# A change to a kernel

A Trainium2 kernel in raw Bass. Each change is traced through the code before it is run; then its result is given, and at the end why.

## The inputs

From the reference program:

~~~python
D_MODEL = 1024
BATCH = 1
SEQ = 256
DEPTH = 2
HEAD_DIM = 64
MLA_HEADS = D_MODEL // 2 // HEAD_DIM
MLA_NOPE = 64
MLA_ROPE = 32
MLA_QK = MLA_NOPE + MLA_ROPE
MLA_V = HEAD_DIM
Q_LORA = 3 * D_MODEL // 8
KV_LORA = D_MODEL // 4
ROPE_THETA = 10000.0
Q_BLOCK = 128
DIL_HEADS = D_MODEL // 2 // HEAD_DIM
DIL_HD = HEAD_DIM
DIL_PATTERNS = ((128, 1), (512, 4), (2048, 16))
DIL_Q_BLOCK = 64
N_BUCKETS = 32
MAX_DIST = 1024
MIX_WIDTH = MLA_HEADS * MLA_V + DIL_HEADS * DIL_HD
IN_SPLITS = (Q_LORA, KV_LORA, MLA_ROPE, DIL_HEADS * DIL_HD, DIL_HEADS * DIL_HD, DIL_HEADS * DIL_HD)
IN_WIDTH = sum(IN_SPLITS)
D_FF = 2816
CONV_W = 3
EPS = 1e-6
GRID_W = 64
CTX_LEN = 256
ATTN_W = D_MODEL // 2
N_Q_HEADS = ATTN_W // HEAD_DIM
N_KV_HEADS = max(1, N_Q_HEADS // 4)
GQA_GROUP = N_Q_HEADS // N_KV_HEADS
KV_W = N_KV_HEADS * HEAD_DIM
ROPE_AXIS_DIM = HEAD_DIM // 2
FOURIER_W = D_MODEL // 4
FOURIER_GROUPS = 4
FOURIER_GROUP_DIM = FOURIER_W // FOURIER_GROUPS
HYENA_BANDS = 16
def setup_inputs(seed=0):
    out = dict(first_inputs(seed))
    for name, value in second_inputs(seed + 1).items():
        if name != "x":
            out[name + "_2"] = value
    return out
def setup_inputs(seed=0):
    import zlib
    import numpy as np
    out = dict(_drawn_inputs(seed))
    spreads = {}
    factors = {'attn_norm': 7.655,
     'g_cq': 8.0,
     'g_ckv': 8.0,
     'g_mla_q': 8.0,
     'g_mla_k': 8.0,
     'g_dil_q': 8.0,
     'g_dil_k': 8.0,
     'conv_b': 5.238,
     'g_pre_mix_2': 3.54,
     'g_post_mix_2': 16.594,
     'g_post_ffn_2': 20.339,
     'g_q_2': 8.0,
     'g_k_2': 8.0,
     'b_hy_conv_2': 30.431,
     'hy_b1_2': 6.263,
     'hy_fr1_2': 8.0,
     'hy_b2_2': 4.174,
     'hy_fr2_2': 8.0,
     'b_ffn_conv_2': 7.129,
     'g_pre_ffn_2': 3.62}
    for name, (base, spread) in spreads.items():
        noise = np.random.default_rng([zlib.crc32(name.encode()), seed]).standard_normal(out[name].shape)
        drawn = base * np.exp(spread * noise) if base else spread * noise
        out[name] = jnp.asarray(drawn.astype(out[name].dtype))
    for name, factor in factors.items():
        out[name] = (out[name] * factor).astype(out[name].dtype)
    return out
~~~

## The kernel

This version passes the check below. Parts that the changes do not touch are left out, as marked.

~~~python
from contextlib import ExitStack
import numpy as np
import concourse.bass as bass
from concourse import mybir
F32 = mybir.dt.float32
I32 = mybir.dt.int32
FR = mybir.dt.float32r
ALU = mybir.AluOpType
ACT = mybir.ActivationFunctionType
AX_X = mybir.AxisListType.X
P = 128
SEQ, D, L = 256, 1024, 2
KD = D // P
NT = SEQ // P
HEADS, HD, MQK, ROPE = 8, 64, 96, 32
QL, KVL = 384, 256
# ... lines 17 to 33 left out
COLS = [("attn_norm", 16), ("ffn_norm", 16), ("g_cq", 6), ("g_ckv", 4), ("g_dil_q", 2), ("g_dil_k", 2),
# ... lines 35 to 38 left out
HALF = ("g_dil_q", "g_dil_k", "hy_b1_2", "hy_fr1_2", "hy_b2_2", "hy_fr2_2")
COL = {}
_at = 0
for _n, _r in COLS:
    COL[_n] = _at
    _at += _r
NCOLS = _at
NGRP = (NCOLS + P - 1) // P
def constants():
# ... lines 48 to 77 left out
    hot = np.zeros((33, 512))
    hot[buck, np.arange(512)] = 1.0
    cnt = (n <= 64) * 1 + ((n % 4 == 0) & (n <= 256)) * 1 + ((n % 16 == 0) & (n <= 1024)) * 1
    hot[32] = np.where(cnt > 0, np.log(np.maximum(cnt, 1)), -1e30)
# ... lines 82 to 89 left out
def build(nc, A, out, known):
    ctx = ExitStack()
    def sb(name, shape, dt=F32):
# ... lines 93 to 95 left out
    with ctx:
# ... lines 97 to 102 left out
        colp = sb("colp", [P, NGRP * P])
# ... lines 104 to 107 left out
        ss = sb("ss", [P, 64])
        rr = sb("rr", [P, 64])
# ... lines 110 to 115 left out
        posi = sb("posi", [P, 2], mybir.dt.int32)
        posf = sb("posf", [P, 2])
        csil = sb("csil", [P, 2, 8])
# ... lines 119 to 125 left out
        def w_at(off, *shape):
            n = int(np.prod(shape))
            v = W[:, off:off + n]
            names = "abcde"[:len(shape)]
            return v.rearrange("p (%s) -> p %s" % (" ".join(names), " ".join(names)),
                               **{c: s for c, s in zip(names[:-1], shape[:-1])}) if len(shape) > 1 else v
# ... lines 132 to 139 left out
        stage = w_at(8192, NGRP, P)
        toep = w_at(0, HEADS, TOEP)
        rcs = w_at(3072, 2, NT, 16)
# ... lines 143 to 176 left out
        V_full = sem("V_full")
        V_free = sem("V_free")
# ... lines 179 to 182 left out
        cond_silu = sem("cond_silu")
# ... lines 184 to 196 left out
        latent_norm = sem("latent_norm")
        mla_heads = sem("mla_heads")
        modulation_ready = sem("modulation_ready")
        ones_written = sem("ones_written")
# ... lines 201 to 203 left out
        rope_in = sem("rope_in")
        row_max = sem("row_max")
        rows_in = sem("rows_in")
        rows_normalised = sem("rows_normalised")
        silu_done = sem("silu_done")
        sine_arg = sem("sine_arg")
        sine_done = sem("sine_done")
        sum_of_squares = sem("sum_of_squares")
        table_in = sem("table_in")
        table_out = sem("table_out")
        table_spread = sem("table_spread")
        vector_step = sem("vector_step")
        x_in = sem("x_in")
# ... lines 217 to 236 left out
        def mark(cat, *key, by=1):
            count[cat] = count.get(cat, 0) + by
            marks[(cat,) + key] = count[cat]
            if cat in ("V_free", "S_free"):
                marks[(cat,) + key] = marks[("n", cat[0]) + key] + 1
            return by
        def at(cat, *key):
            return known.get((cat,) + key, 1)
        def bank(kind, *key):
            n = known.get(("n", kind) + key, 0)
            return (PSV if kind == "V" else PSS)[:, n % 4, :]
# ... lines 248 to 251 left out
        lat = view(S2, 3200, NT, QL + KVL)
# ... lines 253 to 260 left out
        def col(name, k, rows=P):
# ... lines 262 to 295 left out
        def add_ffn(wu, wd, ph):
            first_piece[ph, "up"] = len(pieces)
            for j in range(NJ):
                add_tiles(kt_cols(wu, j * P, P), kt_cols(wu, DFF + j * P, P))
            first_piece[ph, "down"] = len(pieces)
            for j in range(0, NJ, 2):
                r = wd[j * P:(j + 2) * P, :].rearrange("(k p) n -> p k n", p=P)
                halves = [(slice(k, k + 1), slice(0, D)) for k in range(2)]
                add_split(2, D, [(halves[k], r[:, k:k + 1, :]) for k in range(2)], halves)
        MOD1 = [{"start": [], "latent": [0], "heads": [1, 2], "ffn": [3, 4]},
                {"start": [5, 6], "latent": [7], "heads": [8, 9], "ffn": [10, 11]}]
        MOD2 = [{"start": [0, 1], "heads": [2], "ffn": [3, 4, 5, 6, 7], "end": [8, 9, 10, 11]},
                {"start": [], "heads": [], "ffn": [], "end": []}]
        def add_mod(l, cs):
            for c in cs:
                for h in range(2):
                    add_raw(A["w_mod_2"][l, h * D // 2:(h + 1) * D // 2, :], 512 * c, 512)
        for l in range(L):
            ph = ("b1", l)
            wi = A["w_in"][l]
            add_mod(0, MOD1[l]["start"])
# ... lines 317 to 320 left out
            add_mod(0, MOD1[l]["latent"])
            for c in range(2):
                add_raw(A["w_uq"][l], 384 * c, 384)
# ... lines 324 to 329 left out
        for l in range(L):
# ... lines 331 to 341 left out
            add_mod(1, MOD2[l]["ffn"])
            add_ffn(A["w_up_2"][l], A["w_down_2"][l], ph)
            add_mod(1, MOD2[l]["end"])
        def slot_view(i):
            kin, n, _ = chunks[i]
            return ring[:, i % SLOTS, 0:kin * n].rearrange("p (k n) -> p k n", k=kin)
        def piece_views(p):
            i, (ks, cs), _ = pieces[p]
            k, n = ks.stop - ks.start, cs.stop - cs.start
            hi, lo = (t[:, p % PIECES, 0:k * n].rearrange("p (k n) -> p k n", k=k) for t in (wH, wL))
            return slot_view(i)[:, ks, cs], hi, lo
        def same_section(p, q):
            while pieces[q][2] != pieces[p][2]:
                q -= 1
            return q
        relb = ones33[0:33, 0:HEADS]
        hot = w_at(12032, 512)[0:33, :]
        tabrow = w_at(17792, 512)[0:HEADS, :]
        invf = w_at(12544, 16)
        sarg = view(S2, 0, 2, NT, 16)
        sar2 = view(S2, 64, 2, NT, 16)
        sar3 = view(S2, 128, 2, NT, 16)
        bands = {0: view(xs[:, 2:4, :].rearrange("p a b -> p (a b)"), 0, 5, TOEP), 5: w_at(16512, 3, TOEP)}
        flip = w_at(17664, P)
        H0 = 5376
# ... lines 367 to 431 left out
        def _(pe):
# ... lines 433 to 436 left out
            def open_(kind, *key):
                n = nth[kind]
                nth[kind] += 1
                marks[("n", kind) + key] = n
                if n >= 4:
                    pe.wait_ge(FREE[kind], n - 3)
                return (PSV if kind == "V" else PSS)[:, n % 4, :]
            def mm(o, a, b, start=True, stop=True):
                return pe.matmul(o, a, b, start=start, stop=stop, skip_group_check=True)
# ... lines 446 to 568 left out
            def hyena_filter(l, part):
                ph = ("filter", l)
                hw1, hw2, hw3 = hws[l]
                if part == 0:
                    pe.wait_ge(block2_in, at("block2_in", "all"))
                    mm(open_("V", ph, "h1")[0:64, 0:SEQ], hw1, zt).then_inc(V_full, mark("V_full", ph, "h1"))
                if part == 1:
                    pe.wait_ge(sine_done, at("sine_done", ph, 1))
                    mm(open_("V", ph, "h2")[0:64, 0:SEQ], hw2, h1[0:64, :]).then_inc(V_full, mark("V_full", ph, "h2"))
                if part == 2:
                    pe.wait_ge(sine_done, at("sine_done", ph, 2))
                    for t in range(NT):
                        mm(open_("V", ph, "h3", t), h2[0:64, t * P:(t + 1) * P], hw3).then_inc(V_full, mark("V_full", ph, "h3", t))
# ... lines 582 to 592 left out
            def ffn(ph, ntok, tiles, act):
# ... lines 594 to 598 left out
                banks = [(t, h, "VS"[t % 2], open_("VS"[t % 2], ph, "down", t, h)) for t in tiles for h in range(2)]
# ... lines 600 to 604 left out
                    if j == NJ - 1:
                        ins.then_inc(FULL[kind], mark(kind + "_full", ph, "down", t, h))
            pe.wait_ge(ident_in, at("ident_in", "all"))
# ... lines 608 to 621 stand in the diff
                modulation(0, MOD1[l]["latent"])
                for kin, base, off in ((3, 0, 0), (2, 3, QL)):
                    for t in range(NT):
                        pe.wait_ge(latent_norm, at("latent_norm", ph, base, t))
                        transposes("VS"[t], (ph, "lat", base, t),
                                   [(lat[:, t, off + k * P:off + (k + 1) * P], slice(k * P, k * P + P)) for k in range(kin)])
                for base, kin, n in ((0, 3, 384), (3, 2, 512)):
                    pe.wait_ge(V_free, at("V_free", ph, "lat", base, 0))
                    pe.wait_ge(S_free, at("S_free", ph, "lat", base, 1))
                    for c in range(2):
                        if base == 0 or c == 0:
# ... lines 633 to 649 left out
                if l == 0:
                    pe.wait_ge(table_spread, at("table_spread", "all"))
                    for h in range(HEADS):
                        src = bands[0][:, h, :] if h < 5 else bands[5][:, h - 5, :]
                        mm(open_("V", "band", h)[:, 0:TOEP], flip, src).then_inc(V_full, mark("V_full", "band", h))
# ... lines 655 to 662 left out
                have_features(ph + ("ffn",), range(NT))
                ffn(ph, SEQ, range(NT), act1)
            for l in range(L):
# ... lines 666 to 669 left out
                def gate_rows(which):
                    for v in range(nt // 2):
                        pe.wait_ge(gate_diag, at("gate_diag", ph, which, v))
                        for h in range(2):
                            b = open_("V", ph, "gate", which, v, h)
# ... lines 675 to 683 stand in the diff
                for m in range(6):
                    tile_split(ntok, ph, "hy", m)
                wf = chunk()
                for s in range(nt // 2):
                    for t in range(NT):
                        pe.wait_ge(FREE["VS"[t]], at("VS"[t] + "_free", ph, "kvf", 2 * s + t))
                    for f in range(2):
                        b = open_("S", ph, "fl", s, f)
                        accum(b[:, :], [(ft[:, 2 * s + t, f * P:(f + 1) * P], foul[:, t, :]) for t in range(NT)], "S", (ph, "fl", s, f))
                    pe.wait_ge(S_free, at("S_free", ph, "fl", s, 1))
                    b = open_("S", ph, "fd", s)
# ... lines 695 to 734 left out
                modulation(1, MOD2[l]["ffn"])
                to_features(ph + ("ffn",), range(nt))
                gate_rows(1)
# ... lines 738 to 748 stand in the diff
                    if who == "pe":
                        sp.wait_ge(used, n)
                    else:
                        sp.wait_ge(piece_split, n)
                v = slot_view(i)
                for (ks, cs), src in parts:
                    sp.dma_start(v[:, ks, cs], src).then_inc(loaded[i % SLOTS], 16)
        def ffn_products(gp, ph, ntok, act):
            def product(j):
                gp.wait_ge(silu_done, at("silu_done", ph, j))
                if j == 0 and ph[0] == "b1":
# ... lines 760 to 781 left out
        def _(gp):
            def load(o, i, cat, *key):
                gp.dma_start(o, i).then_inc(SEM[cat], mark(cat, *key, by=16))
            gp.memset(ones[:, :], 1.0).then_inc(ones_written, mark("ones_written", "all"))
            gp.memset(ones33[:, :], 1.0).then_inc(ones_written, mark("ones_written", "all"))
            gp.memset(stage[:, NGRP - 1, :], 0.0).then_inc(ones_written, mark("ones_written", "all"))
            gp.wait_ge(ones_written, at("ones_written", "all"))
# ... lines 789 to 795 left out
            for l in range(L):
                if l:
                    gp.wait_ge(mla_heads, at("mla_heads", ("b1", l - 1)))
                for j, nm in enumerate(("g_mla_q", "g_mla_k")):
                    load(gq1[:, j, :], A[nm][l:l + 1, :].to_broadcast([P, MQK]), "gain1_in", l)
                if l == 0:
                    gp.wait_ge(V_free, at("V_free", "table"))
                    load(tab_dram, tabrow, "table_out", "all")
                    gp.wait_ge(table_out, at("table_out", "all"))
# ... lines 805 to 807 left out
                if l == L - 1:
                    gp.wait_ge(V_free, at("V_free", ("b1", l), "out", 1, 1))
# ... lines 810 to 815 left out
                    for t in range(NT):
                        load(xs[:, 2 + t, :], A["ctx_2"][0, t * P:(t + 1) * P, :], "block2_in", "all")
                    for f in range(L):
                        for j, nm in enumerate(("g_q_2", "g_k_2")):
                            load(gq2[:, f, j, :], A[nm][f:f + 1, :].to_broadcast([P, HD]), "block2_in", "all")
                ffn_products(gp, ("b1", l), SEQ, act1)
            for l in range(L):
                ffn_products(gp, ("b2", l), SEQ if l == L - 1 else 512, act2)
            gp.wait_ge(residual_updated, at("residual_updated", ("b2", L - 1), "ffn", 1))
            for t in range(NT):
                load(out[0, t * P:(t + 1) * P, :], xs[:, t, :], "out_stored", "all")
            gp.wait_ge(out_stored, at("out_stored", "all"))
# ... lines 828 to 834 stand in the diff
                return 1
            def told(cat, *key):
                by = mark(cat, *key)
                newest[0], newest[1] = SEM[cat], marks[(cat,) + key]
                return by
            def wrap(x, k, r):
                v.tensor_scalar(k, x, INV2PI, MAGIC, ALU.mult, ALU.add).then_inc(vector_step, step())
                v.wait_ge(vector_step, steps[0])
                v.tensor_scalar(k, k, MAGIC, None, ALU.subtract).then_inc(vector_step, step())
                v.wait_ge(vector_step, steps[0])
                src = x
                for c in (C1, C2, C3):
                    v.scalar_tensor_tensor(r, k, -c, src, ALU.mult, ALU.add).then_inc(vector_step, step())
                    v.wait_ge(vector_step, steps[0])
                    src = r
                return v.tensor_scalar(r, r, PI_IN, -PI_IN, ALU.min, ALU.max)
            def rms(dst, sums, n, scale=None):
                v.wait_ge(newest[0], newest[1])
                v.wait_ge(vector_step, steps[0])
                x, y, t = nwt[0:P, 0, 0:size(dst)], dst, nwt[0:P, 1, 0:size(dst)]
                if len(dst.shape) == 3:
                    x, t = (a.rearrange("p (t h) -> p t h", h=dst.shape[2]) for a in (x, t))
                v.tensor_scalar(x, sums, n * EPS, None, ALU.add).then_inc(vector_step, step())
                v.wait_ge(vector_step, steps[0])
                v.tensor_scalar(t.bitcast(I32), x.bitcast(I32), 1, None, ALU.logical_shift_right).then_inc(vector_step, step())
                v.wait_ge(vector_step, steps[0])
                v.tensor_scalar(y.bitcast(I32), t.bitcast(I32), -1.0, 1597463007.0, ALU.mult, ALU.add).then_inc(vector_step, step())
                v.wait_ge(vector_step, steps[0])
                for _ in range(3):
                    v.tensor_tensor(t, y, y, ALU.mult).then_inc(vector_step, step())
                    v.wait_ge(vector_step, steps[0])
                    v.scalar_tensor_tensor(t, t, -0.5, x, ALU.mult, ALU.mult).then_inc(vector_step, step())
                    v.wait_ge(vector_step, steps[0])
                    v.scalar_tensor_tensor(y, t, 1.5, y, ALU.add, ALU.mult).then_inc(vector_step, step())
                    v.wait_ge(vector_step, steps[0])
                if scale is not None:
                    v.tensor_scalar(dst, dst, scale, None, ALU.mult).then_inc(vector_step, step())
                    v.wait_ge(vector_step, steps[0])
# ... lines 873 to 881 left out
            def split_out(dst, src, cat, *key):
                k, c = dst
                v.tensor_copy(hH[:, k, c], src).then_inc(vector_step, step())
                v.wait_ge(vector_step, steps[0])
                return v.tensor_tensor(hL[:, k, c], src, hH[:, k, c].bitcast(F32), ALU.subtract).then_inc(SEM[cat], told(cat, *key))
            def to_features(ph, tiles, gain, shift=None, mod=(0, ()), before=None):
                tiles = list(tiles)
                for i in range(len(tiles) + 2):
                    if i < len(tiles):
                        t = tiles[i]
                        if before:
                            before(t)
# ... lines 894 to 899 stand in the diff
                        t = tiles[i - 1]
                        if i >= 3:
                            v.wait_ge(feat_split, at("feat_split", ph, tiles[i - 3]))
                        v.wait_ge(V_full, at("V_full", ph, "hT", t))
                        b = bank("V", ph, "hT", t)
                        for k in range(4):
                            o, src = raw_h[:, t % 2, k, :], b[:, k * P:(k + 1) * P]
                            if shift:
                                ins = v.tensor_scalar(o, src, gain(k, t), shift(k, t), ALU.mult, ALU.add)
                            else:
                                ins = v.tensor_scalar(o, src, gain(k, t), None, ALU.mult)
# ... lines 911 to 916 left out
            def add_down(ph):
                def add(t):
                    if t >= NT:
                        return
                    for h in range(2):
# ... lines 922 to 924 left out
                        v.tensor_tensor(x, x, b[:, :], ALU.add).then_inc(FREE["VS"[t]], told("VS"[t] + "_free", ph, "down", t, h))
                return add
            def attention(ph, units):
                n = len(units)
                for i in range(n + 4):
                    if i < n:
                        u = units[i]
                        g = u["nseg"]
                        if u["bias"] is not None:
# ... lines 934 to 939 left out
                            src = sc(i)
                        else:
                            v.wait_ge(S_full, at("S_full", ph, "score", i))
                            src = bank("S", ph, "score", i)
# ... lines 944 to 978 left out
                        v.tensor_copy(mrow[:, :], bank("V", "modrow", l, cs[i])[0:2, :]).then_inc(V_free, told("V_free", "modrow", l, cs[i]))
# ... lines 980 to 982 left out
                    v.tensor_tensor(modc[:, l, :, 4 * c:4 * c + 4], bank("V", "modcol", l, c)[:, 0:8].rearrange("p (m v) -> p v m", v=2),
                                    colp[:, m:m + 4].unsqueeze(1).to_broadcast([P, 2, 4]), ALU.add).then_inc(V_free, told("V_free", "modcol", l, c))
            def hyena_filter(l, part):
                ph = ("filter", l)
                if part < 2:
# ... lines 988 to 990 left out
                    v.tensor_scalar(ha[0:64, :], bank("V", ph, h)[0:64, 0:SEQ], col(bn, l, 64), col(fn, l, 64),
                                    ALU.add, ALU.mult).then_inc(V_free, told("V_free", ph, h))
                    v.wait_ge(V_free, at("V_free", ph, h))
                    wrap(ha[0:64, :], hk[0:64, :], ha[0:64, :]).then_inc(sine_arg, told("sine_arg", ph, part + 1))
                if part == 2:
                    v.wait_ge(block2_in, at("block2_in", "all"))
                    for t in range(NT):
                        v.wait_ge(V_full, at("V_full", ph, "h3", t))
                        v.tensor_tensor(hfil[:, t, :], bank("V", ph, "h3", t), decay[:, t, :], ALU.mult).then_inc(V_free, told("V_free", ph, "h3", t))
                    v.wait_ge(V_free, at("V_free", ph, "h3", 1))
                    v.tensor_tensor(hsum[:, :, :], hfil[:, :, 0:HYW], hfil[:, :, HYW:512], ALU.add).then_inc(vector_step, step())
                    v.tensor_tensor(hdif[:, :, :], hfil[:, :, 0:HYW], hfil[:, :, HYW:512], ALU.subtract).then_inc(vector_step, step())
# ... lines 1003 to 1013 left out
                        v.tensor_copy(KFL[l][:, f_, :, :], bank("V", ph, "KF", f_).rearrange("p (r c) -> p r c", r=2)).then_inc(V_free, told("V_free", ph, "KF", f_))
            def ffn_taps(ph, ntok, wname, l):
                for j in range(NJ):
# ... lines 1017 to 1019 left out
                    for g in range(2):
# ... lines 1021 to 1025 left out
                        taps(b[g], cbuf(2 * j + g)[:, 0:ntok], ntok, col(wname, l * 132 + u), None, True).then_inc(vector_step, step())
# ... lines 1027 to 1030 left out
                        taps(b[g], cbuf(2 * j + g)[:, 0:ntok], ntok, None, col(wname, l * 132 + 88 + u), False).then_inc(V_free, told("V_free", ph, "up", j, g))
            def rotate(x1, x2, c, s, tmp):
                v.tensor_tensor(tmp[0], x1, c, ALU.mult)
                v.tensor_tensor(tmp[1], x2, s, ALU.mult)
                v.tensor_tensor(tmp[2], x2, c, ALU.mult)
                v.tensor_tensor(tmp[3], x1, s, ALU.mult).then_inc(vector_step, step())
# ... lines 1037 to 1067 stand in the diff
                v.tensor_copy(lat[:, 0, 0:QL], b[:, 0:QL]).then_inc(V_free, told("V_free", ph, "in", 0, 0))
                splits_to(first_piece[ph, "in", 1] + 3)
                v.wait_ge(V_full, at("V_full", ph, "in", 1, 0))
                b = bank("V", ph, "in", 1, 0)
                v.tensor_copy(lat[:, 0, QL:QL + KVL], b[:, 0:KVL])
                v.tensor_copy(qk[:, 0, 8:16, 64:96], b[:, KVL:KVL + ROPE].unsqueeze(1).to_broadcast([P, 8, ROPE])).then_inc(V_free, told("V_free", ph, "in", 1, 0))
                for c in range(3):
                    splits_to(first_piece[ph, "in", 2 + c] + 3)
                    v.wait_ge(V_full, at("V_full", ph, "in", 2 + c, 0))
                    b = bank("V", ph, "in", 2 + c, 0)
# ... lines 1078 to 1089 stand in the diff
                    b = bank("V", ph, "lat", base, 0)
                    for k in range(kin):
                        ins = v.tensor_scalar(latT[:, base + k, 0:P], b[:, k * P:(k + 1) * P], col(nm, l * kin + k), None, ALU.mult)
                    ins.then_inc(V_free, told("V_free", ph, "lat", base, 0))
# ... lines 1094 to 1096 left out
                    v.tensor_copy(qk[:, 0, 4 * c:4 * c + 4, :], b[:, 0:384].rearrange("p (h d) -> p h d", h=4)).then_inc(V_free, told("V_free", ph, "lift", 0, c, 0))
# ... lines 1098 to 1101 left out
                    v.tensor_copy(vh[:, 0, 4 * c:4 * c + 4, :], bh[:, :, 64:128]).then_inc(V_free, told("V_free", ph, "lift", 3, c, 0))
                v.wait_ge(head_squares, at("head_squares", ph, "dil"))
                v.tensor_reduce(hr[:, 0:32].rearrange("p (k h) -> p k h", k=8), sqd.rearrange("p k (h d) -> p k h d", h=4),
                                    AX_X, ALU.add).then_inc(vector_step, step())
# ... lines 1106 to 1108 left out
                v.tensor_scalar(hk_, hk_, float(np.sqrt(HD)), None, ALU.mult).then_inc(vector_step, step())
# ... lines 1110 to 1114 left out
                v.wait_ge(newest[0], newest[1])
                v.wait_ge(vector_step, steps[0])
                v.tensor_reduce(hr[:, 0:32], sq_heads.rearrange("p (h d) -> p h d", h=32), AX_X, ALU.add).then_inc(vector_step, step())
                v.wait_ge(vector_step, steps[0])
                rms(hr[:, 0:32], hr[:, 0:32], MQK)
                v.tensor_scalar(hk_, hk_, float(np.sqrt(MQK)), None, ALU.mult).then_inc(vector_step, step())
                v.wait_ge(vector_step, steps[0])
                v.tensor_tensor(x, x, hr[:, 0:32].unsqueeze(2).to_broadcast([P, 32, MQK]), ALU.mult).then_inc(vector_step, step())
                v.wait_ge(vector_step, steps[0])
                v.wait_ge(gain1_in, at("gain1_in", l))
                for j in range(2):
                    x = qk[:, :, 8 * j:8 * j + 8, :]
                    v.tensor_tensor(x, x, gq1[:, j, :].unsqueeze(1).unsqueeze(1).to_broadcast([P, NT, 8, MQK]), ALU.mult).then_inc(vector_step, step())
                v.wait_ge(vector_step, steps[0])
                v.wait_ge(sine_done, at("sine_done", "rope"))
# ... lines 1130 to 1148 left out
                        v.tensor_copy(toep[:, h, :], bank("V", "band", h)[:, 0:TOEP]).then_inc(V_free, told("V_free", "band", h))
                attention(ph, units1)
                for c in range(2):
                    splits_to(first_piece[ph, "out", c] + 3, 0 if c else 2)
                    for t in range(NT if c == 0 else 0):
# ... lines 1154 to 1156 left out
                        v.tensor_tensor(x, x, b[:, :], ALU.add).then_inc(V_free, told("V_free", ph, "out", c, t))
                def add_out(t):
                    v.wait_ge(V_full, at("V_full", ph, "out", 1, t))
                    x = xs[:, t, 512:D]
                    v.tensor_tensor(x, x, bank("V", ph, "out", 1, t), ALU.add).then_inc(V_free, told("V_free", ph, "out", 1, t))
# ... lines 1162 to 1165 left out
            for l in range(L):
# ... lines 1167 to 1170 left out
                if l == 0:
                    v.wait_ge(block2_in, at("block2_in", "all"))
# ... lines 1173 to 1175 left out
                for w, (pre, post) in enumerate((("g_pre_mix_2", "g_post_mix_2"), ("g_pre_ffn_2", "g_post_ffn_2"))):
                    gcols = [colp[:, COL[n] + 8 * l:COL[n] + 8 * l + 8].unsqueeze(1).to_broadcast([P, 2, 8]) for n in (pre, post)]
                    v.scalar_tensor_tensor(modg[:, w, :, :], modc[:, l, :, 24 * w + 8:24 * w + 16], 1.0, gcols[0], ALU.add, ALU.mult).then_inc(vector_step, step())
                    v.tensor_tensor(gac[:, w, :, :], modc[:, l, :, 24 * w + 16:24 * w + 24], gcols[1], ALU.mult).then_inc(vector_step, step())
                v.wait_ge(vector_step, steps[0])
                v.tensor_copy(posf[:, 0:1], modg[:, 0, 0, 0:1]).then_inc(modulation_ready, told("modulation_ready", ph))
                v.wait_ge(vector_step, steps[0])
                def gate_rows(w):
                    for s in range(nt // 2):
                        if s:
                            v.wait_ge(V_full, at("V_full", ph, "gate", w, s - 1, 1))
                        for k in range(KD):
                            ins = v.tensor_scalar(diag[:, k, :], ident[:, :], gac[:, w, s, k:k + 1], None, ALU.mult)
                        ins.then_inc(gate_diag, told("gate_diag", ph, w, s))
                        for h in range(2):
                            v.wait_ge(V_full, at("V_full", ph, "gate", w, s, h))
                            b = bank("V", ph, "gate", w, s, h)
                            v.tensor_copy(gg[:, s, h * 512:(h + 1) * 512], b[:, :]).then_inc(V_free, told("V_free", ph, "gate", w, s, h))
                def post(stage_, tiles):
                    for t in tiles:
                        v.wait_ge(sum_of_squares, at("sum_of_squares", ph, "post", stage_, t))
                        rms(rr[:, 4 + t:5 + t], ss[:, 4 + t:5 + t], D, SQD)
# ... lines 1198 to 1206 stand in the diff
                    b = bank("V", ph, "q", t)
                    v.tensor_copy(bqk[:, t, 0:8, :].rearrange("p (j g) d -> p g j d", g=2),
                                       b[:, :].rearrange("p (g j d) -> p g j d", g=2, d=HD)).then_inc(V_free, told("V_free", ph, "q", t))
# ... lines 1210 to 1218 left out
                for m in range(6):
# ... lines 1220 to 1224 left out
                    taps(b, c, ntok, col("w_hy_conv_2", 18 * l + m), None, True).then_inc(vector_step, step())
# ... lines 1226 to 1233 left out
                for t0, t1, h0, h1_ in parts:
                    n, nh = t1 - t0, h1_ - h0
                    h_ = hr[:, 0:40].rearrange("p (t h) -> p t h", t=4)[:, t0:t1, h0:h1_]
                    v.tensor_reduce(h_, sqb[:, t0:t1, h0:h1_, :], AX_X, ALU.add).then_inc(vector_step, step())
# ... lines 1238 to 1240 left out
                    v.tensor_scalar(hk_, hk_, float(np.sqrt(HD)), None, ALU.mult).then_inc(vector_step, step())
                    v.wait_ge(vector_step, steps[0])
                    x = bqk[:, t0:t1, h0:h1_, :]
                    v.tensor_tensor(x, x, h_.unsqueeze(3).to_broadcast([P, n, nh, HD]), ALU.mult).then_inc(vector_step, step())
                    v.wait_ge(vector_step, steps[0])
                    for j, hs in ((0, (0, 8)), (1, (8, 10))):
                        if hs[0] >= h0:
                            x = bqk[:, t0:t1, hs[0]:hs[1], :]
                            v.tensor_tensor(x, x, gq2[:, l, j, :].unsqueeze(1).unsqueeze(1).to_broadcast([P, n, hs[1] - hs[0], HD]), ALU.mult).then_inc(vector_step, step())
# ... lines 1250 to 1268 left out
                    v.tensor_copy(uT.rearrange("p t c -> p (t c)"), b[:, :]).then_inc(V_free, told("V_free", ph, "uT", s))
# ... lines 1270 to 1298 left out
                    v.tensor_copy(bqT[:, 0:4, t * P:(t + 1) * P], b[:, :].rearrange("p (k n) -> p k n", k=4)).then_inc(V_free, told("V_free", ph, "bqT", t))
# ... lines 1300 to 1306 left out
                            v.tensor_copy(mixo[:, t, c * 512:(c + 1) * 512], b[:, :]).then_inc(V_free, told("V_free", ph, "out", c, t))
# ... lines 1308 to 1319 left out
                        v.tensor_copy(mixo[:, t, h * 512:(h + 1) * 512], b[:, :]).then_inc(V_free, told("V_free", ph, "down", t, h))
# ... lines 1321 to 1324 left out
        def _(ac):
# ... lines 1326 to 1363 left out
            def attention(ph, units):
                n = len(units)
                for i in range(n + 2):
                    if i < n:
# ... lines 1368 to 1371 left out
                        src = sc(i)
                        if u["bias"] is None:
                            ac.wait_ge(S_full, at("S_full", ph, "score", i))
                            src = bank("S", ph, "score", i)
# ... lines 1376 to 1390 left out
            def ffn_centre(ph, ntok, wname, bname, l):
                for j in range(NJ + 1):
                    if ph == ("b1", L - 1) and j - 1 in FILTER_AT:
                        f, part = FILTER_AT[j - 1]
                        if part < 2:
                            ac.wait_ge(sine_arg, at("sine_arg", ("filter", f), part + 1))
                            ac.activation((h1, h2)[part][0:64, :], ha[0:64, :], ACT.Sin).then_inc(sine_done, mark("sine_done", ("filter", f), part + 1))
# ... lines 1398 to 1408 left out
                            ac.activation(cbuf(2 * j + g)[:, 0:ntok], b[:, 0:ntok], ACT.Identity,
                                              scale=col(wname, l * 132 + 44 + u), bias=col(bname, l * 44 + u)).then_inc(centre_tap, mark("centre_tap", ph, j, g))
                    if j >= 1:
# ... lines 1412 to 1443 stand in the diff
                copy(lat[:, 1, 0:QL], b[:, 0:QL]).then_inc(S_free, mark("S_free", ph, "in", 0, 1))
                splits_to(first_piece[ph, "in", 1] + 3)
                ac.wait_ge(S_full, at("S_full", ph, "in", 1, 1))
                b = bank("S", ph, "in", 1, 1)
                copy(lat[:, 1, QL:QL + KVL], b[:, 0:KVL])
# ... lines 1449 to 1455 left out
                for base, off, n in ((0, 0, QL), (3, QL, KVL)):
                    for t in range(NT):
                        ac.wait_ge(FREE["VS"[t]], at("VS"[t] + "_free", ph, "in", 1 if base else 0, t))
# ... lines 1459 to 1462 left out
                for kin, base, nm in ((3, 0, "g_cq"), (2, 3, "g_ckv")):
                    ac.wait_ge(S_full, at("S_full", ph, "lat", base, 1))
# ... lines 1465 to 1467 left out
                    ins.then_inc(S_free, mark("S_free", ph, "lat", base, 1))
# ... lines 1469 to 1581 left out
def kernel(**inputs):
# ... lines 1583 to 1588 left out
    for _ in range(2):
        nc = _bacc.Bacc("TRN2", target_bir_lowering=False, num_devices=1)
        A = {n[3:]: nc.dram_tensor(n, a.shape, mybir.dt.from_np(a.dtype), kind="ExternalInput").ap() for n, a in arrays.items()}
# ... lines 1592 to 1595 left out
~~~

## The check

Each version is built for the chip and then run in the instruction-level simulator with its race detector on. The run must end, and the outputs must be finite and agree with the reference within bounds. A version can fail by a data race, a semaphore race, a deadlock, NaN or inf, wrong values, a read of memory that it has not written, or a refusal by the build. The simulator fills memory that was never written with NaN and refuses most reads of bytes that still belong to an earlier tile. The race detector takes semaphore waits and drains, with what follows from them, as order. Queue order serves between TensorE's matmuls and transposes, except in the row-tile case below; on another engine it does not order a compute instruction's write after an earlier compute instruction's read, whatever the distance. It also counts as data races, when nothing orders them, two engines on one PSUM bank and 32-partition quadrant, reads included; two matmuls from different row tiles of one tiling mode into one bank and quadrant; and two Pool instructions in which different Q7 cores both read or both write the same 16 partitions, the cores being counted from each operand's start partition. A wait on an engine's compute instruction covers its earlier compute instructions. Most reads of SBUF or PSUM bytes last written under another tensor's name are refused, padding included.

## Change 1, to the kernel above

~~~diff
--- before.py
+++ after.py
@@ -608,14 +608,15 @@
             pe.wait_ge(rows_in, at("rows_in", "all"))
             for g in range(0, NGRP, 4):
                 transposes("V", ("cols", g), [(stage[:, g + k, :], slice(k * P, k * P + P)) for k in range(min(4, NGRP - g))])
-            pe.wait_ge(table_in, at("table_in", "all"))
-            pe.wait_ge(ones_written, at("ones_written", "all"))
-            ins = mm(open_("V", "table")[0:HEADS, 0:512], relb, hot)
-            ins.then_inc(V_full, mark("V_full", "table"))
             for l in range(L):
                 ph = ("b1", l)
                 modulation(0, MOD1[l]["start"])
                 to_features(ph + ("mix",), range(NT))
+                if l == 0:
+                    pe.wait_ge(table_in, at("table_in", "all"))
+                    pe.wait_ge(ones_written, at("ones_written", "all"))
+                    ins = mm(open_("V", "table")[0:HEADS, 0:512], relb, hot)
+                    ins.then_inc(V_full, mark("V_full", "table"))
                 have_features(ph + ("mix",), range(NT))
                 for i, n in enumerate((QL, KVL + ROPE, 512, 512, 512)):
                     project_split(range(NT), [n] * NT, (ph, "in", i))
@@ -675,9 +676,9 @@
                             for k in range(4):
                                 ins = mm(b[:, k * P:(k + 1) * P], ones[:, :], diag[:, 4 * h + k, :])
                             ins.then_inc(V_full, mark("V_full", ph, "gate", which, v, h))
-                gate_rows(0)
                 modulation(1, MOD2[l]["start"])
                 to_features(ph + ("mix",), range(4))
+                gate_rows(0)
                 have_features(ph + ("mix",), range(4))
                 project_split(range(nt), [512] * nt, (ph, "q"))
                 project_split(range(4), [512] * nt + [256] * (4 - nt), (ph, "kvf"))
@@ -738,11 +739,28 @@
                 have_features(ph + ("ffn",), range(nt))
                 ffn(ph, ntok, range(nt), act2)
                 modulation(1, MOD2[l]["end"])
+        def parameter_rows(eng, half):
+            eng.wait_ge(ones_written, at("ones_written", "all"))
+            n = 0
+            for name, rows in COLS:
+                dims = " ".join("abc"[:len(A[name].shape)])
+                w = 64 if name in HALF else P
+                src = A[name].rearrange(f"{dims} -> ({dims})").rearrange("(r n) -> r n", n=w)
+                r = 0
+                while r < rows:
+                    g, p0 = divmod(COL[name] + r, P)
+                    k = min(rows - r, P - p0)
+                    for c in range(0, P, w):
+                        n += 1
+                        if n % 2 == half:
+                            eng.dma_start(stage[p0:p0 + k, g, c:c + w], src[r:r + k, :]).then_inc(rows_in, mark("rows_in", "all", by=16))
+                    r += k
         @block.sync
         def _(sp):
             sp.dma_start(xs[:, 0, :], A["x"][0, 0:P, :]).then_inc(x_in, mark("x_in", "all", by=16))
             sp.dma_start(xs[:, 1, :], A["x"][0, P:SEQ, :]).then_inc(x_in, mark("x_in", "all", by=16))
             sp.dma_start(ident[:, :], A["k_ident"]).then_inc(ident_in, mark("ident_in", "all", by=16))
+            parameter_rows(sp, 0)
             for i, (kin, n, parts) in enumerate(chunks):
                 if i >= SLOTS:
                     who, n = freed[i - SLOTS]
@@ -828,7 +846,7 @@
         @block.vector
         def _(v):
             steps = [0]
-            newest = [V_free, 1]
+            newest = [x_in, at("x_in", "all")]
             def step():
                 steps[0] += 1
                 mark("vector_step", steps[0])
@@ -894,6 +912,8 @@
                         v.wait_ge(sum_of_squares, at("sum_of_squares", ph, t))
                         rms(rr[:, t:t + 1], ss[:, t:t + 1], D)
                         v.tensor_scalar(xn[:, t % 2, :], xs[:, t, :], rr[:, t:t + 1], SQD, ALU.mult, ALU.mult).then_inc(rows_normalised, told("rows_normalised", ph, t))
+                    if i == 1 and ph == ("b1", 0, "mix"):
+                        columns()
                     if i == 1:
                         modulation(*mod)
                     if 1 <= i <= len(tiles):
@@ -1037,31 +1057,35 @@
                 v.wait_ge(vector_step, steps[0])
                 v.tensor_tensor(x1, tmp[0], tmp[1], ALU.subtract).then_inc(vector_step, step())
                 return v.tensor_tensor(x2, tmp[2], tmp[3], ALU.add)
-            for g in range(0, NGRP, 4):
-                n = min(4, NGRP - g) * P
-                v.wait_ge(V_full, at("V_full", "cols", g))
-                v.tensor_copy(colp[:, g * P:g * P + n], bank("V", "cols", g)[:, 0:n]).then_inc(V_free, told("V_free", "cols", g))
-            v.wait_ge(V_full, at("V_full", "table"))
-            v.tensor_copy(tabrow, bank("V", "table")[0:HEADS, :]).then_inc(V_free, told("V_free", "table"))
-            v.wait_ge(rope_in, at("rope_in", "all"))
-            v.tensor_copy(posf[:, :], posi[:, :]).then_inc(vector_step, step())
-            v.wait_ge(vector_step, steps[0])
-            for t in range(NT):
-                v.tensor_scalar(sar2[:, 0, t, :], invf, posf[:, t:t + 1], None, ALU.mult).then_inc(vector_step, step())
-            v.wait_ge(vector_step, steps[0])
-            f = "p a b -> p (a b)"
-            wrap(sar2[:, 0, :, :].rearrange(f), sar3[:, 0, :, :].rearrange(f), sarg[:, 1, :, :].rearrange(f)).then_inc(vector_step, step())
-            v.wait_ge(vector_step, steps[0])
-            v.tensor_scalar(sarg[:, 0, :, :], sarg[:, 1, :, :], 0.5, None, ALU.mult).then_inc(sine_arg, told("sine_arg", "rope"))
-            v.wait_ge(sine_done, at("sine_done", "rope"))
-            v.tensor_tensor(rcs[:, 0, :, :], rcs[:, 0, :, :], rcs[:, 0, :, :], ALU.mult).then_inc(vector_step, step())
-            v.wait_ge(vector_step, steps[0])
-            v.tensor_scalar(rcs[:, 0, :, :], rcs[:, 0, :, :], -2.0, 1.0, ALU.mult, ALU.add).then_inc(vector_step, step())
+            def columns(*_):
+                for g in range(0, NGRP, 4):
+                    n = min(4, NGRP - g) * P
+                    v.wait_ge(V_full, at("V_full", "cols", g))
+                    v.tensor_copy(colp[:, g * P:g * P + n], bank("V", "cols", g)[:, 0:n]).then_inc(V_free, told("V_free", "cols", g))
+            def table_and_angles():
+                v.wait_ge(V_full, at("V_full", "table"))
+                v.tensor_copy(tabrow, bank("V", "table")[0:HEADS, :]).then_inc(V_free, told("V_free", "table"))
+                v.wait_ge(rope_in, at("rope_in", "all"))
+                v.tensor_copy(posf[:, :], posi[:, :]).then_inc(vector_step, step())
+                v.wait_ge(vector_step, steps[0])
+                for t in range(NT):
+                    v.tensor_scalar(sar2[:, 0, t, :], invf, posf[:, t:t + 1], None, ALU.mult).then_inc(vector_step, step())
+                v.wait_ge(vector_step, steps[0])
+                f = "p a b -> p (a b)"
+                wrap(sar2[:, 0, :, :].rearrange(f), sar3[:, 0, :, :].rearrange(f), sarg[:, 1, :, :].rearrange(f)).then_inc(vector_step, step())
+                v.wait_ge(vector_step, steps[0])
+                v.tensor_scalar(sarg[:, 0, :, :], sarg[:, 1, :, :], 0.5, None, ALU.mult).then_inc(sine_arg, told("sine_arg", "rope"))
+                v.wait_ge(sine_done, at("sine_done", "rope"))
+                v.tensor_tensor(rcs[:, 0, :, :], rcs[:, 0, :, :], rcs[:, 0, :, :], ALU.mult).then_inc(vector_step, step())
+                v.wait_ge(vector_step, steps[0])
+                v.tensor_scalar(rcs[:, 0, :, :], rcs[:, 0, :, :], -2.0, 1.0, ALU.mult, ALU.add).then_inc(vector_step, step())
             v.wait_ge(x_in, at("x_in", "all"))
             for l in range(L):
                 ph = ("b1", l)
                 to_features(ph + ("mix",), range(NT), lambda k, t: col("attn_norm", l * 8 + k), mod=(0, MOD1[l]["start"]),
                             before=add_down(("b1", l - 1)) if l else None)
+                if l == 0:
+                    table_and_angles()
                 splits_to(first_piece[ph, "in", 0] + 3)
                 v.wait_ge(V_full, at("V_full", ph, "in", 0, 0))
                 b = bank("V", ph, "in", 0, 0)
@@ -1078,12 +1102,12 @@
                     o = (dqk[:, 0, 0:8, :], dqk[:, 0, 8:16, :], dvh[:, 0, :, :])[c]
                     v.tensor_copy(o, b[:, :].rearrange("p (h d) -> p h d", h=8)).then_inc(V_free, told("V_free", ph, "in", 2 + c, 0))
                 for base, off, n in ((0, 0, QL), (3, QL, KVL)):
+                    c = 8 + (2 if base else 0)
+                    v.wait_ge(sum_of_squares, at("sum_of_squares", ph, "lat", base, 1))
+                    rms(rr[:, c:c + 2], ss[:, c:c + 2], n)
                     for t in range(NT):
-                        v.wait_ge(sum_of_squares, at("sum_of_squares", ph, "lat", base, t))
-                        c = 8 + (2 if base else 0) + t
-                        rms(rr[:, c:c + 1], ss[:, c:c + 1], n)
                         x = lat[:, t, off:off + n]
-                        v.tensor_scalar(x, x, rr[:, c:c + 1], float(np.sqrt(n)), ALU.mult, ALU.mult).then_inc(latent_norm, told("latent_norm", ph, base, t))
+                        v.tensor_scalar(x, x, rr[:, c + t:c + t + 1], float(np.sqrt(n)), ALU.mult, ALU.mult).then_inc(latent_norm, told("latent_norm", ph, base, t))
                 modulation(0, MOD1[l]["latent"])
                 for kin, base, nm in ((3, 0, "g_cq"), (2, 3, "g_ckv")):
                     v.wait_ge(V_full, at("V_full", ph, "lat", base, 0))
@@ -1198,9 +1222,9 @@
                         v.scalar_tensor_tensor(mixo[:, t, :], mixo[:, t, :], rr[:, 4 + t:5 + t], gg[:, t // 2, :], ALU.mult, ALU.mult).then_inc(vector_step, step())
                         v.wait_ge(vector_step, steps[0])
                         v.tensor_tensor(xs[:, t, :], xs[:, t, :], mixo[:, t, :], ALU.add).then_inc(residual_updated, told("residual_updated", ph, stage_, t))
-                gate_rows(0)
                 to_features(ph + ("mix",), range(4), lambda k, t: modg[:, 0, t // 2, k:k + 1],
                             lambda k, t: modc[:, l, t // 2, k:k + 1], (1, MOD2[l]["start"]))
+                gate_rows(0)
                 splits_to(first_piece[ph, "q"] + 3)
                 for t in range(0, nt, 2):
                     v.wait_ge(V_full, at("V_full", ph, "q", t))
@@ -1412,32 +1436,21 @@
                         ac.wait_ge(V_free, at("V_free", ph, "up", j - 1, 1))
                         o = cbuf(2 * (j - 1))[:, 0:ntok]
                         ac.activation(o, o, ACT.Silu).then_inc(silu_done, mark("silu_done", ph, j - 1))
-            ac.wait_ge(ones_written, at("ones_written", "all"))
-            for name, rows in COLS:
-                dims = " ".join("abc"[:len(A[name].shape)])
-                w = 64 if name in HALF else P
-                src = A[name].rearrange(f"{dims} -> ({dims})").rearrange("(r n) -> r n", n=w)
-                r = 0
-                while r < rows:
-                    g, p0 = divmod(COL[name] + r, P)
-                    k = min(rows - r, P - p0)
-                    for c in range(0, P, w):
-                        ac.dma_start(stage[p0:p0 + k, g, c:c + w], src[r:r + k, :]).then_inc(rows_in, mark("rows_in", "all", by=16))
-                    r += k
-            ac.wait_ge(V_free, at("V_free", "cols", 4))
-            ac.activation(csil[:, :, :].rearrange("p a b -> p (a b)"), colp[:, COL["c_2"]:COL["c_2"] + 16], ACT.Silu).then_inc(cond_silu, mark("cond_silu", "all"))
-            ac.wait_ge(sine_arg, at("sine_arg", "rope"))
-            ac.activation(rcs[:, :, :, :].rearrange("p a b c -> p (a b c)"), sarg.rearrange("p a b c -> p (a b c)"), ACT.Sin).then_inc(sine_done, mark("sine_done", "rope"))
+            parameter_rows(ac, 1)
             ac.wait_ge(x_in, at("x_in", "all"))
             for l in range(L):
                 ph = ("b1", l)
                 for t in range(NT):
                     if l:
                         ac.wait_ge(FREE["VS"[t]], at("VS"[t] + "_free", ("b1", l - 1), "down", t, 1))
-                    elif t == 0:
-                        ac.wait_ge(sine_done, at("sine_done", "rope"))
                     sumsq(xs[:, t, :], D, t, ph + ("mix",), t)
+                if l == 0:
+                    ac.wait_ge(V_free, at("V_free", "cols", 4))
+                    ac.activation(csil[:, :, :].rearrange("p a b -> p (a b)"), colp[:, COL["c_2"]:COL["c_2"] + 16], ACT.Silu).then_inc(cond_silu, mark("cond_silu", "all"))
                 to_features(ph + ("mix",), range(NT), lambda k, t: col("attn_norm", l * 8 + k))
+                if l == 0:
+                    ac.wait_ge(sine_arg, at("sine_arg", "rope"))
+                    ac.activation(rcs[:, :, :, :].rearrange("p a b c -> p (a b c)"), sarg.rearrange("p a b c -> p (a b c)"), ACT.Sin).then_inc(sine_done, mark("sine_done", "rope"))
                 splits_to(first_piece[ph, "in", 0] + 3)
                 ac.wait_ge(S_full, at("S_full", ph, "in", 0, 1))
                 b = bank("S", ph, "in", 0, 1)
~~~

### Trace

1. Hunks in order.
   - PE: the "table" matmul (relb, hot) moves from before the layer loop to after `to_features` of ("b1",0,"mix").
   - PE block 2: `gate_rows(0)` moves behind `modulation` and `to_features`.
   - `parameter_rows(eng, half)`: the `stage` loads are divided between the SP and ACT queues, on `rows_in`.
   - Vector: `newest` now starts at x_in.
   - Vector `to_features`: `columns()` is called at i == 1.
   - Vector: column copies become `columns`; table and angles become `table_and_angles`, called after `to_features` when l == 0.
   - Vector latent: one `rms` over two columns of rr/ss.
   - Vector block 2: `gate_rows(0)` goes after `to_features`.
   - ACT: loads, `csil` and the rope Sin move; one `sine_done` wait is removed.

2. `parameter_rows`. Both engines wait for `ones_written`, so the memset of `stage[:, NGRP-1, :]` precedes every load. n starts at 1 and `n % 2 == half` gives SP the even loads and ACT the odd ones, so each load is issued once. Every issued load adds 16 and marks ("rows_in","all"); the last mark is the full total. PE waits for that total, which no subset of the increments can reach. The SP and ACT queues sharing one semaphore is harmless when the only wait is for the whole sum. Each mark is made before the `then_inc` of its own DMA.

3. V bank numbers. Before: cols0 = 0, cols4 = 1, table = 2. After: cols0 = 0, cols4 = 1, hT0 = 2, hT1 = 3, table = 4, as MOD1[0]["start"] is [] and adds none. The mark of V_free is n + 1, so Vector must free in the same order. At i = 0 it normalises tile 0. At i = 1 it normalises tile 1, runs `columns` (V_free 1, 2), then frees hT0 (3). At i = 2 it frees hT1 (4). `table_and_angles` frees table (5). The orders match. Table at n = 4 uses bank 0 and waits for V_free >= 1, which is the cols0 copy.

4. Does the new order form a cycle? Vector at i = 1 needs sum_of_squares of tile 1; ACT issues both `sumsq` calls before it waits for V_free cols 4. `columns` needs PE's cols transposes, which need only `rows_in` and the printed start waits. ACT's Sin waits for `sine_arg`, issued by Vector after `table_and_angles` begins; Vector's `sine_done` wait needs ACT to finish its `to_features`, whose hT inputs PE produces before the table. Gp waits for V_free table = 5, which Vector reaches. No printed cycle.

5. Who orders the reads of `colp`? On ACT, `wait_ge(V_free, at("V_free","cols",4))`, value 2, precedes both csil and the attn_norm gains. That side closes.

6. On Vector, `columns` ends with `v.tensor_copy(colp[:, 512:...], bank(...)).then_inc(V_free, ...)` for g = 4, after the g = 0 copy that writes colp[:, 0:512]. attn_norm is first in COLS, at columns 0 to 15, so it lies in the g = 0 copy. Next printed: `modulation(*mod)` with an empty list, then at i = 1, t = 0, `i >= 3` is false, then `wait_ge(V_full, at("V_full", ph, "hT", 0))`, then four `tensor_scalar` with `gain(k, t)` = col("attn_norm", k), a [P,1] scalar read from colp[:, k].

7. Does the V_full wait imply that the colp copies finished? The hT0 transposes on PE open n = 2, and `open_` waits only if n >= 4, so no V_free wait stands before them. Their data wait is on `rows_normalised` of tile 0, told at i = 0, before `columns` existed in the queue. hT1 at n = 3 has no V_free wait either. The V_full waits inside `columns` cover PE's transposes, not Vector's copies. So V_full hT0 carries no completion of either copy.

8. Could `rms` supply the order, as it waits for `newest`? The `rms` of tile 1 is issued before `columns` in the same trip, and there is no third tile. Before the change, every later `rms` waited on newest, and the table, wrap and `sine_done` chain stood between the colp copies and the first gain read. That chain is now behind the reads. The body of Vector's `modulation` is partly left out; with no chunks its per-chunk lines emit nothing, and nothing printed shows an unconditional V_free wait.

9. Does Vector queue order serve instead? The Trainium skill's VectorE page states that the DRAIN does not make a same-engine read-after-write safe, and describes stale per-partition scalar operands. It adds that one intervening DVE op removed the staleness in its measurement; here the g = 4 copy does intervene for attn_norm. The check, however, counts waits and drains as order and grants queue order to TensorE only. The surrounding code waits on its own semaphore even after V_free writes, as in `v.wait_ge(V_free, at("V_free", ph, h))` before `wrap`. The pair colp write (g = 0) and gain read is thus unordered.

10. Latent rms. ACT squares t = 0 then 1 for each base, so the wait for t = 1 covers both. dst is rr[:, 8:10] or rr[:, 10:12], size 2, within nwt. The final step wait of `rms` precedes `rr[:, c + t:c + t + 1]`. The second call waits on newest = latent_norm (0, 1). Nothing is lost.

11. Initial `newest = [x_in, ...]`: x_in is complete and Vector waits on it already; steps[0] is 0 at the first `rms`. Sound.

12. `gate_rows(0)` in block 2: on both engines the order is modulation banks, hT0 to hT3, then the gates, so V marks agree. `gac` is ordered by the vector_step wait before `modulation_ready`. Aliases of diag, gg, xn and S2 regions are in lines left out, and no verdict rests on them.

13. Weighing: counts, order of frees, DMA totals and latent columns hold. The one fault shown is Vector's attn_norm scalar reads of colp with no wait for the copies that `columns` has just issued; it is present on every schedule. The simulator may well execute in order with right values, so the forecast is a reported data race. The remaining doubt is whether the detector accepts a write-then-read on Vector with another instruction between.

Verdict before the run: it fails with a data race (chance of passing: 27 in 100).

### Result

The version failed with a data race.

~~~text
RaceCondition: Single-core race (core 0)
READ(colp) without proper synchronization with prior op WRITE(colp) which is DVE instruction #27, but this READ is only synchronized with DVE instructions through #25.
Prior Instruction I-11640 : DVE TensorCopy wait:S[V_full]>=1 out=[dt.float32@colp_set:[[1024, 128], [1, 512]]] in=[dt.float32@psv_set:[[2048, 128], [1, 512]]]  update:S[V_free]++1
Current Instruction I-11644 : DVE TensorScalarPtr wait:S[V_full]>=3 out=[dt.float32@W_set+11520:[[18688, 128], [1, 128]]] in=[dt.float32@psv_set+1024:[[2048, 128], [1, 128]], dt.float32@colp_set:[[1024, 128], [1, 1]]] op0=AluOpType.mult reverse0=False op1=AluOpType.bypass reverse1=False apply_transpose=False is_tensor_scalar_addr=False is_scalar_tensor_tensor=False is_tensor_tensor_scan=False negate_second_output=False 
~~~

## Trying a fix

Steps 6 to 9 found it: I-11640 is the g = 0 copy, DVE #27, and I-11644 reads its gain, synchronised through #25. Its output, raw_h at W+11520, likely continues over hot (12032) and invf (12544), which the change now reads after the features; both move into unused band space.

~~~diff
--- before.py
+++ after.py
@@ -356,7 +356,7 @@
             return q
         relb = ones33[0:33, 0:HEADS]
-        hot = w_at(12032, 512)[0:33, :]
+        hot = w_at(16512, 512)[0:33, :]
         tabrow = w_at(17792, 512)[0:HEADS, :]
-        invf = w_at(12544, 16)
+        invf = w_at(17024, 16)
         sarg = view(S2, 0, 2, NT, 16)
         sar2 = view(S2, 64, 2, NT, 16)
@@ -1063,7 +1063,7 @@
                     v.wait_ge(V_full, at("V_full", "cols", g))
                     v.tensor_copy(colp[:, g * P:g * P + n], bank("V", "cols", g)[:, 0:n]).then_inc(V_free, told("V_free", "cols", g))
+                v.wait_ge(V_free, at("V_free", "cols", 4))
             def table_and_angles():
                 v.wait_ge(V_full, at("V_full", "table"))
-                v.tensor_copy(tabrow, bank("V", "table")[0:HEADS, :]).then_inc(V_free, told("V_free", "table"))
                 v.wait_ge(rope_in, at("rope_in", "all"))
                 v.tensor_copy(posf[:, :], posi[:, :]).then_inc(vector_step, step())
@@ -1072,4 +1072,5 @@
                     v.tensor_scalar(sar2[:, 0, t, :], invf, posf[:, t:t + 1], None, ALU.mult).then_inc(vector_step, step())
                 v.wait_ge(vector_step, steps[0])
+                v.tensor_copy(tabrow, bank("V", "table")[0:HEADS, :]).then_inc(V_free, told("V_free", "table"))
                 f = "p a b -> p (a b)"
                 wrap(sar2[:, 0, :, :].rearrange(f), sar3[:, 0, :, :].rearrange(f), sarg[:, 1, :, :].rearrange(f)).then_inc(vector_step, step())
~~~

The wait for V_free 2 orders both colp copies before every gain read and cannot block, since Vector itself has already issued both increments. Band rows likely overwrite the new places of hot and invf only after V_free of table, and that increment now follows both reads. Counts keep their order. Left-out aliases, such as S2 or diag, and left-out users of the band region are the remaining risk; a pass is somewhat likelier than not. Chance of passing: 64 in 100.

The patched version passed the check.

The run confirms that the patched version passes the check; it was not run on a chip. The wait cures the `colp` race. No run tested the moves of `hot` and `invf`, or the later `tabrow` copy, alone. That copy now also waits for `rope_in`. The cause guesses at left-out lines for `raw_h`. Its "unused band space" holds only until the view `5: w_at(16512, 3, TOEP)` is filled; that the filling comes after the `V_free` of `table` also rests on lines left out.

## Why change 1 failed

The check counts waits and drains as order and gives queue order to TensorE only; that rule decides the case. In the first kernel the copies preceded `table`, `posf` and `wrap`, whose `vector_step` waits covered them.

On a chip this pair is unclear: the Trainium skill's VectorE page says DRAIN does not protect such a read, yet one intervening DVE op removed the staleness measured, and the g = 4 copy intervenes.

The trace in hindsight. The forecast was right. Step 7 decided it, with step 8 excluding `rms`. The result settles the doubt in step 13: the detector does report a write-then-read on Vector with one copy between. Step 8 rested partly on the left-out body of `modulation`, and the message bears it out. Step 12 set aliases aside because their lines are left out, for block 2 only; the likely overlap of `raw_h` with `hot` and `invf` was never raised. The patched version moves both, so no run shows whether that overlap alone would fail.

To carry over. When a Vector producer is moved next to its reader, list the waits and drains that used to lie between them and check that a remaining one covers the producer. When an instruction that reads a scratch view is moved behind another phase, compare that view's offsets with what the phase writes.
